# A change to a kernel

A Trainium2 kernel in Tile. Each change is traced through the code before it is run; then its result is given, and at the end why.

## The inputs

From the reference program:

~~~python
D_MODEL = 1024
BATCH = 1
SEQ = 512
DEPTH = 1
CHUNK = 64
CONV_CH = D_MODEL
CONV_WIDTH = 31
SG_WIDTH = D_MODEL
SG_HEADS = 8
SG_HEAD_DIM = SG_WIDTH // SG_HEADS
SG_BLOCK = 128
N_GROUPS = 4
EXPERTS_PER_GROUP = 8
N_EXPERTS = N_GROUPS * EXPERTS_PER_GROUP
TOP_K = 2
D_EXPERT = D_MODEL // 2
EXPERT_BLOCK = 256
IN_COLS = 2 * CONV_CH + 2 * SG_WIDTH + 2 * D_MODEL
EPS = 1e-6
DEPTH_2 = 2
N_META = 16
MIX_WIDTH = D_MODEL
ATTN_WIDTH = MIX_WIDTH // 2
CONV_WIDTH_2 = MIX_WIDTH - ATTN_WIDTH
HEAD_DIM = 64
N_Q_HEADS = ATTN_WIDTH // HEAD_DIM
N_KV_HEADS = 2
GROUP = N_Q_HEADS // N_KV_HEADS
KV_WIDTH = N_KV_HEADS * HEAD_DIM
CONV_GROUPS = 8
CONV_K = 3
WINDOW = 128
BLOCK = 128
LEAD_PAD = BLOCK - N_META
ROPE_THETA = 500000.0
ROT_DIM = HEAD_DIM // 4
D_FF = 4 * D_MODEL
IN_WIDTH = ATTN_WIDTH + 2 * KV_WIDTH + 3 * CONV_WIDTH_2
_drawn_inputs = setup_inputs
def setup_inputs(seed=0):
    out = dict(first_inputs(seed))
    for name, value in second_inputs(seed + 1).items():
        if name != "x":
            out[name + "_2"] = value
    return out
def setup_inputs(seed=0):
    import zlib
    import numpy as np
    out = dict(_drawn_inputs(seed))
    spreads = {}
    factors = {'sg_ln_g': 8.712,
     'b_sg': 18.482,
     'b_router_group': 50.854,
     'b_router_expert': 31.675,
     'sinks_2': 8.0,
     'conv_b': 3.312,
     'conv_ln_g': 5.864,
     'conv_ln_b': 6.898,
     'b_conv_out': 2.813,
     'sg_ln_b': 23.046,
     'b_sg_out': 3.339,
     'b_out': 3.79,
     'norm_ffn_g': 5.009}
    for name, (base, spread) in spreads.items():
        noise = np.random.default_rng([zlib.crc32(name.encode()), seed]).standard_normal(out[name].shape)
        drawn = base * np.exp(spread * noise) if base else spread * noise
        out[name] = __import__('jax').numpy.asarray(drawn.astype(out[name].dtype))
    for name, factor in factors.items():
        out[name] = (out[name] * factor).astype(out[name].dtype)
    return out
~~~

## The kernel

This version passes the check below. Parts that the changes do not touch are left out, as marked.

~~~python
from collections import deque
from contextlib import ExitStack
import numpy as np
import concourse.bacc as _bacc
import concourse.bass as bass
import concourse.tile as tile
from concourse import mybir
from concourse.bass import ds
from concourse.bass_utils import run_bass_kernel_spmd
F32 = mybir.dt.float32
F32R = mybir.dt.float32r
BF16 = mybir.dt.bfloat16
# ... lines 13 to 16 left out
PSUM = bass.MemoryType.PSUM
D = 1024
KC = 8
T = 512
NT = 4
EPS = 1e-6
TAPS = 31
UNIT = 1024
NE = 32
# ... lines 26 to 31 stand in the diff
        for name, w in spec:
            self.at[name] = (n, w)
            n += w
        self.n = n
# ... lines 36 to 42 stand in the diff
    ("g4", 4), ("e8", 8), ("sort", 32), ("cap", 32), ("off", 1), ("pid", 1), ("p64", 1),
])
C2 = Cols([("pre", 8), ("post", 8), ("mpre", 8), ("mpost", 8), ("ag", 4), ("cg", 4), ("cw", 12)])
class Stream:
    def __init__(self, nc, raw, parts, ahead):
        self.nc, self.raw, self.parts, self.ahead = nc, raw, parts, ahead
        self.todo, self.ready, self.split = deque(), deque(), 0
    def plan(self, *sources):
        self.todo.extend((s, True) for s in sources)
    def plan_raw(self, *sources):
        self.todo.extend((s, False) for s in sources)
    def _emit(self):
        nc = self.nc
        src, cut = self.todo.popleft()
        src = src() if callable(src) else src
        w = self.raw.tile([128, UNIT], F32, tag="raw", name="raw")
        nc.sync.dma_start(w, src)
        if not cut:
            self.ready.append((w, None))
            return
        hi = self.parts.tile([128, UNIT], F32R, tag="whi", name="whi")
        lo = self.parts.tile([128, UNIT], F32R, tag="wlo", name="wlo")
        nc.scalar.activation(hi, w, AF.Copy)
# ... lines 66 to 71 stand in the diff
        if u[1] is not None:
            self.split -= 1
        return u
    def prefetch(self, n):
        while self.todo and (not self.ready or self.split < n and len(self.ready) - self.split < 6):
            self._emit()
class Kernel:
    def __init__(self, tc, a, dbg=None):
        self.tc, self.nc, self.a, self.dbg = tc, tc.nc, a, dbg or {}
        self.bg = deque()
    def run_bg(self, n):
        while n > 0 and self.bg:
            n -= self.bg.popleft()()
    def split(self, hi, lo, src):
        self.nc.scalar.activation(hi, src, AF.Copy)
        self.nc.vector.tensor_tensor(lo, src, hi.bitcast(F32), op=ALU.subtract)
    def mm3(self, out, whi, wlo, xhi, xlo, first, last):
        mm = self.nc.tensor.matmul
        mm(out, whi, xhi, start=first, stop=False)
        mm(out, whi, xlo, start=False, stop=False)
        mm(out, wlo, xhi, start=False, stop=last)
    def dense(self, ps, x, w=None):
        hi, lo = w or self.ws.get()
        for k in range(KC):
            s = slice(k * 128, (k + 1) * 128)
            self.mm3(ps, hi[:, s], lo[:, s], x[k][0], x[k][1], k == 0, k == KC - 1)
    def mm3x(self, out, shi, slo, whi, wlo, first, last):
        mm = self.nc.tensor.matmul
        mm(out, shi, whi, start=first, stop=False)
        mm(out, shi, wlo, start=False, stop=False)
        mm(out, slo, whi, start=False, stop=last)
    def rstd_cols(self, ps, r, tiles, acc, mean):
        nc = self.nc
        for i, (o, n) in enumerate(tiles):
            nc.tensor.matmul(ps[:n, i:i + 1], acc[:, o:o + n], mean, start=True, stop=True)
        for s in self.runs(tiles):
            n = tiles[s.start][1]
            nc.scalar.activation(r[:n, s], ps[:n, s], AF.Sqrt, bias=self.eps[:n])
            nc.vector.reciprocal(r[:n, s], r[:n, s])
    @staticmethod
    def runs(tiles):
        s = 0
        while s < len(tiles):
            e = s
            while e < len(tiles) and tiles[e][1] == tiles[s][1]:
                e += 1
            yield slice(s, e)
            s = e
    def diag(self, out, r, tiles):
        for i, (o, n) in enumerate(tiles):
            self.nc.vector.tensor_scalar(out[:n, o:o + n], self.ident[:n, :n], r[:n, i:i + 1], None, op0=ALU.mult)
    def bcast(self, ps, r, diag, tiles):
        self.diag(diag, r, tiles)
        self.nc.tensor.matmul(ps, self.ones, diag, start=True, stop=True)
# ... lines 126 to 132 stand in the diff
        self.mean = pool.tile([128, 128], F32, name="mean")
        nc.vector.memset(self.mean, 1.0 / D)
        self.eps = pool.tile([128, 1], F32, name="eps")
        nc.vector.memset(self.eps, EPS)
# ... lines 137 to 147 stand in the diff
    def col(self, name, i):
        o, _ = C1.at[name]
        return self.c1[:, o + i:o + i + 1]
    TT = [(i * 128, 128) for i in range(NT)]
    def chunk(self, name, dt=F32):
        return self.ck.tile([128, T], dt, tag="ck", bufs=39, name=name)
    def bank(self, name, shape=(128, T)):
# ... lines 155 to 367 stand in the diff
        wr = rp.tile([128, KC, 4 + NE], F32, name="wr")
        nc.sync.dma_start(wr, self.a["wr"])
        x = []
        for c in range(KC):
            x.append(self.chunk("x0"))
            nc.sync.dma_start(x[c], self.a["xT"][c])
        acc, hg = self.chunk("acc"), [None] * KC
        tok = rt.tile([128, NT, D], F32, name="tok")
        pl = [self.bank("pl") for _ in range(NT)]
        def tokens(c):
# ... lines 378 to 380 left out
            p = self.bank("pt")
# ... lines 382 to 384 left out
        for c in range(KC):
# ... lines 386 to 389 left out
            nc.vector.tensor_scalar(hg[c], x1[c], self.col("g_ffn", c), None, op0=ALU.mult)
            if c == 0:
                nc.scalar.activation(acc, x1[c], AF.Square)
            else:
                sq = self.chunk("sq")
# ... lines 395 to 398 left out
                nc.scalar.activation(rp.tile([128, 1], F32, name="warm"), self.eps, AF.Sqrt)
        tokens(KC - 1)
        return acc, tok, pl
    def warm(self, n):
        p = self.bank("warm")
        for _ in range(n):
            self.nc.tensor.matmul(p.rearrange("p (a b) -> p a b", a=4), self.ones_b,
                                  self.ones_b[:, None, :].to_broadcast([128, 4, 128]), start=True, stop=True)
    def router(self, acc, tok, pl, rp):
        nc, a = self.nc, self.a
        V, tt = nc.vector, nc.vector.tensor_tensor
# ... lines 410 to 413 left out
        def first(name, vals, m, iota, n):
# ... lines 415 to 425 left out
        nc.sync.dma_start(br, bass.AP(tensor=a["br"].tensor, offset=a["br"].offset, ap=[[0, 128], [1, n]]))
        pr, r = self.bank("pr"), new("r", NT)
        self.rstd_cols(pr, r, self.TT, acc, self.mean[:, :1])
        L = new("L", NT, n)
        for t in range(NT):
            V.scalar_tensor_tensor(L[:, t], pl[t][:, :n], r[:, t:t + 1], br, op0=ALU.mult, op1=ALU.add)
        hh, hl = [[None] * 2 for _ in range(NT)], [[None] * 2 for _ in range(NT)]
# ... lines 433 to 436 left out
        self.hh, self.hl = hh, hl
# ... lines 438 to 442 left out
        gl, el = L[:, :, 0:4], L[:, :, 4:n].rearrange("p t (g e) -> p t g e", g=4)
        gm = new("gm", NT)
        V.tensor_reduce(gm, gl, op=ALU.max, axis=AX.X)
# ... lines 446 to 449 left out
        tt(m4, el, og[:, :, :, None].to_broadcast([128, NT, 4, 8]), op=ALU.mult)
# ... lines 451 to 453 left out
        V.tensor_reduce(v1, e8, op=ALU.max, axis=AX.X)
        o1 = first("e1", e8, v1, self.cst("e8"), 8)
        V.scalar_tensor_tensor(e8, o1, -3.0e38, e8, op0=ALU.mult, op1=ALU.add)
        V.tensor_reduce(v2, e8, op=ALU.max, axis=AX.X)
        o2 = first("e2", e8, v2, self.cst("e8"), 8)
        A = []
        for i, o in enumerate((o1, o2)):
            A.append(new(f"A{i}", NT, 4, 8))
            tt(A[i], og[:, :, :, None].to_broadcast([128, NT, 4, 8]), o[:, :, None, :].to_broadcast([128, NT, 4, 8]),
               op=ALU.mult)
        A = [t.rearrange("p t g e -> p t (g e)") for t in A]
# ... lines 465 to 470 stand in the diff
            o = pk[:, t * NE:(t + 1) * NE]
            for s in range(t):
                nc.tensor.matmul(o, self.ones_b, Ab[:, s], start=s == 0, stop=False)
            nc.tensor.matmul(o, self.tri_b, Ab[:, t], start=t == 0, stop=True)
        pn = self.bank("pn")
# ... lines 476 to 550 left out
        def keys_rows(i):
            pb, kb = self.bank("pb"), self.chunk("keyb")
# ... lines 553 to 572 left out
        def begin():
            self.xg, self.onehot = {}, {}
            self.setup(0)
            self.warm(8)
            lower(0)
            lower(1)
            self.gather(0, 0, 1, 2, 3)
            order()
            weights()
            self.gather(0, 4, 5)
            self.gather(0, 6, 7)
# ... lines 584 to 597 left out
    def steps(groups):
        out, due = [], None
        for g, blocks in enumerate(groups):
            for b, ps in enumerate(blocks):
# ... lines 602 to 605 left out
                due = ("down", g, b, 0)
        return out + [due]
    def expert_units(self):
        we, nc = self.a["we"], self.nc
        state = {}
        def src(p, j):
            def get():
                if p < NSTAT:
                    return we[p, j]
                if p not in state:
                    state[p] = nc.sync.value_load(self.eoi[0:1, p:p + 1], min_val=0, max_val=NE - 1)
                return we[ds(state[p], 1), j].rearrange("o p n -> (o p) n")
# ... lines 618 to 624 left out
    def setup(self, g):
        blocks, table = self.groups[g], self.rwp if g else self.rw
        nb = len(blocks)
        P = []
# ... lines 629 to 639 left out
        self.xg[g] = [[self.chunk("xg", F32R) for _ in range(4)] for _ in blocks]
        self.onehot[g] = P
    def gather(self, g, *cs):
        blocks, P = self.groups[g], self.onehot[g]
        n = 128 * len(blocks)
        pg = [self.bank("pg") for _ in cs]
        for s, src in enumerate((self.hh, self.hl)):
# ... lines 647 to 656 left out
    def experts(self, x1, rp, rest):
        nc, ws = self.nc, self.ws
        V, mm = nc.vector, nc.tensor.matmul
        groups, xg, onehot = self.groups, self.xg, self.onehot
# ... lines 661 to 746 left out
        class Spread:
            def __init__(self):
                self.pieces, self.left, self.credit = deque(), 1, 0.0
            def put(self, pieces, slots, wait):
                self.pieces.extend(pieces)
                self.left, self.credit, self.wait = slots, 0.0, wait
# ... lines 753 to 764 left out
        def slot(n=1):
            gathers.slot(n)
            combines.slot(n)
        def later(batch):
            if batch:
                combines.run(99)
                combines.put([lambda c=c: combine(batch, c) for c in range(KC)], 32, 4)
        rest = deque(rest)
        batch, prev = [], None
        steps = self.steps(groups)
# ... lines 775 to 812 left out
        V, mm = nc.vector, nc.tensor.matmul
        tt, ts, stt = V.tensor_tensor, V.tensor_scalar, V.scalar_tensor_tensor
# ... lines 815 to 898 left out
    MID = 272
# ... lines 900 to 903 left out
        return self.p2.tile([128, 2, 512], F32, tag="mm", bufs=3, name=name)
    def b2(self, name):
        return self.p2.tile([128, 512], F32, tag="b", bufs=2, name=name)
# ... lines 907 to 917 left out
    def products(self, units, outs, x, hook=None, order=range(KC)):
        mm = self.nc.tensor.matmul
        for n, k in enumerate(order):
            if hook:
                hook(n)
            s = slice(k * 128, (k + 1) * 128)
            for (hi, lo), parts in zip(units, outs):
                for i, (w, xi) in enumerate(((hi, 0), (hi, 1), (lo, 0))):
                    for o, cols in parts:
                        mm(o, w[:, s], x[k][xi][:, cols], start=n == 0 and i == 0, stop=n == KC - 1 and i == 2)
# ... lines 928 to 933 left out
        u, ps = self.ws.get(), self.pair("p")
# ... lines 935 to 949 left out
        us, ps = [self.ws.get(2) for _ in range(3)], [self.pair("p") for _ in range(3)]
# ... lines 951 to 971 left out
        us, ps = [self.ws.get(2 - i) for i in range(3)], [self.pair("p") for _ in range(3)]
# ... lines 973 to 992 left out
        def __init__(self, k, mean, meta, cols=None):
            self.k, self.mean, self.meta, self.cols = k, mean, meta, cols
            self.acc = [k.c2.tile([128, k.MID], F32, tag="acc", bufs=4, name="acc") for _ in range(2)]
# ... lines 996 to 1008 left out
            sq = k.c2.tile([128, k.MID], F32, tag="sq", bufs=2, name="sq")
# ... lines 1010 to 1016 left out
            pr, r = k.b2("pr"), k.c2.tile([128, 4], F32, tag="r", bufs=6, name="r")
# ... lines 1018 to 1031 left out
        def diag(self, hf, r, tiles):
            k, nc = self.k, self.k.nc
            self.d[hf] = d = k.c2.tile([128, k.MID], F32, tag="d", bufs=2, name="d")
            for i, (o, n) in enumerate(tiles):
                o -= hf * k.MID
                nc.vector.tensor_scalar(d[:n, o:o + n], k.ident[:n, :n], r[:n, i:i + 1], None, op0=ALU.mult)
# ... lines 1038 to 1051 left out
                t = k.c2.tile([128, 4], F32, tag="pw", bufs=4, name="pw")
# ... lines 1053 to 1063 left out
                t = [k.c2.tile([128, 4], F32, tag="pw", bufs=4, name="pw") for _ in range(2)]
# ... lines 1065 to 1073 left out
        o, _ = C2.at[name]
# ... lines 1075 to 1082 left out
    def block2(self, h, out):
        nc, a = self.nc, self.a
        V = nc.vector
        tt, ts, stt = V.tensor_tensor, V.tensor_scalar, V.scalar_tensor_tensor
# ... lines 1087 to 1091 left out
        mean = self.mean[:, :1]
# ... lines 1093 to 1104 left out
        of, op = C1.at["g_fin"][0], C2.at["pre"][0]
        tt(gg, self.c1[:, of:of + KC], self.c2t[:, 0, op:op + KC], op=ALU.mult)
        aa = []
        sx, sg = self.chunk2("sx"), self.chunk2("sg")
# ... lines 1109 to 1130 left out
        us, ps = [self.ws.get(2 - i) for i in range(3)], [self.pair("p") for _ in range(3)]
        self.products(us, [self.parts(p, True) for p in ps], aa, first)
        squares(KC - 1)
        early = []
# ... lines 1135 to 1144 left out
            pr, r = self.b2("pr"), self.c2.tile([128, 3, 5], F32, name="rf")
# ... lines 1146 to 1171 left out
        for l in range(2):
# ... lines 1173 to 1285 left out
            def tile(t):
                u = Tile()
                u.nq, u.q0 = 128, NM + t * 128
                u.k0 = 0 if t == 0 else u.q0 - 128
                u.ncol = 144 if t == 0 else 256
                u.m0 = 256 - u.ncol
                own = vtok[:, t * 128:t * 128 + 128]
                if t == 0:
                    u.blocks = [(0, NM, vmeta), (NM, 128, own)]
                else:
                    u.blocks = [(0, 128, vtok[:, t * 128 - 128:t * 128]), (128, 128, own)]
                return u
# ... lines 1298 to 1377 left out
            def gated(i, hf, p, c):
                tt(yB[i + 1][:, c], p, yB[i + 1][:, c], op=ALU.mult)
                cb.add(hf, yB[i + 1][:, c])
                if (hf, i) == (0, 1):
                    ca.stats(1)
                if (hf, i) == (1, 0):
                    ca.spread(1)
                    attn_outs(1)
            def conv_out(hf):
                c = self.half(meta, hf)
                def weighted(n):
                    f = yB[n - 4][:, c]
                    if hf == 0:
                        ys[n] = self.hl2("y")
                    stt(f, f, col("cg", n - 4), cb.pb[hf], op0=ALU.mult, op1=ALU.mult)
                    act(ys[n][0][:, c], f, AF.Copy)
                def lower(n):
                    tt(ys[n][1][:, c], yB[n - 4][:, c], ys[n][0][:, c].bitcast(F32), op=ALU.subtract)
                return range(4, KC), weighted, lower
# ... lines 1397 to 1411 left out
            def added(o, chain, gain, dst, pre):
                def make(hf):
                    cols = self.half(meta, hf)
                    def normed(c):
                        stt(o[c][:, cols], o[c][:, cols], col(gain, c), chain.pb[hf], op0=ALU.mult, op1=ALU.mult)
# ... lines 1417 to 1428 left out
            sq, hid, ff = Chain(mean, meta), [], []
            early = []
# ... lines 1431 to 1434 left out
            pw = None
            for qt in range(4):
# ... lines 1437 to 1445 left out
                for c in range(len(hid), KC):
                    p, view = self.dense2(am, meta)
                    t, hl = self.chunk2("t"), self.hl2("h")
# ... lines 1449 to 1453 left out
                for c in range(KC if qt < 3 else 5):
# ... lines 1455 to 1463 left out
                    if qt == 2 and c == 0:
                        pw = sq.powers()
# ... lines 1466 to 1473 left out
            if last:
                def put(make):
                    def out_(hf):
                        order, normed, plus = make(hf)
# ... lines 1478 to 1488 left out
            else:
                aa, early = [None] * KC, []
# ... lines 1491 to 1500 left out
def units_dense(w):
    k, m = w.shape
    return w.reshape(k // 128, 128, m // 128, 128).transpose(2, 1, 0, 3).reshape(m // 128, 128, k)
# ... lines 1504 to 1507 left out
def interleave(a, b):
    k, m = a.shape
    return np.stack([a.reshape(k, m // 128, 128), b.reshape(k, m // 128, 128)], axis=2).reshape(k, 2 * m)
# ... lines 1511 to 1516 left out
    on = (d < 16)[:, None]
# ... lines 1518 to 1527 left out
def shape_consts():
    p, rows = np.arange(128), lambda v: np.broadcast_to(np.asarray(v), (128, len(v)))
    e = np.arange(NE)
    v = {
# ... lines 1532 to 1536 left out
        "cap": rows(np.where((e >= NSTAT) & (e < NSTAT + NHEAVY), 128, 64)),
        "off": np.where((p >= 32) & (p < 64), 32, 0)[:, None], "pid": p[:, None], "p64": p[:, None] % 64 + KEY * (p[:, None] // 64),
    }
    return np.concatenate([v[n] for n in CS.at], axis=1).astype(np.float32)
def pack(i):
    f = lambda n: np.asarray(i[n], dtype=np.float32)
    w_in, b_in = f("w_in")[0], f("b_in")[0]
    blocks = [w_in[:, j * D:(j + 1) * D] for j in range(6)]
    bb = [b_in[j * D:(j + 1) * D] for j in range(6)]
    cols = lambda v: v.reshape(-1, 128).T
    o = {}
    o["xT"] = np.ascontiguousarray(f("x")[0].T.reshape(KC, 128, T))
    o["cs"] = shape_consts()
    vals = {
        "g_mix": cols(f("norm_mix_g")[0]), "b_a1": cols(bb[0]), "b_a2": cols(bb[1]), "b_u": cols(bb[2]),
        "b_ga": cols(bb[4]), "b_gb": cols(bb[5]), "conv_b": cols(f("conv_b")[0]),
# ... lines 1553 to 1568 stand in the diff
    o["br"] = np.concatenate([f("b_router_group")[0], f("b_router_expert")[0]])[None]
    gate, up, dn = f("w_expert_gate")[0], f("w_expert_up")[0], f("w_expert_down")[0]
    we = np.empty((NE, 12, 128, UNIT), np.float32)
    for j, w in ((0, gate), (1, up)):
        we[:, j:8:2] = w.reshape(NE, 4, 2, 128, 512).transpose(0, 1, 3, 2, 4).reshape(NE, 4, 128, UNIT)
    we[:, 8:] = dn.reshape(NE, 4, 128, D)
    o["we"] = we
    heads = np.concatenate([np.arange(n * 64, n * 64 + 64) for n in HEADS])
    o["rope"], o["rot"], o["mask"] = rope_consts()
    o["metaT"] = f("meta_tokens_2").T.reshape(KC, 128, 16)
    o["sinks"] = f("sinks_2")[:, HEADS]
    c2, w2 = [], []
    for l in range(2):
# ... lines 1582 to 1586 left out
        c2.append(np.concatenate([v[n] for n in C2.at], axis=1))
        w = f("w_in_2")[l]
        wq, wk, wv, wb, wc, wh = np.split(w, [512, 640, 768, 1280, 1792], axis=1)
        w2.append(units_dense(np.concatenate([wk, wv, wq[:, heads], interleave(wc, wh), wb], axis=1)))
        wo = f("w_out_2")[l]
        w2.append(units_dense(np.concatenate([wo[:512][heads], wo[512:]], axis=0)))
        up, dn = f("w_up_2")[l], f("w_down_2")[l]
        for qt in range(4):
            w2.append(units_dense(up[:, qt * D:(qt + 1) * D]))
            w2.append(units_dense(dn[qt * D:(qt + 1) * D]))
    o["c2"], o["w2"] = np.stack(c2, axis=1), np.concatenate(w2)
    return {k: np.ascontiguousarray(v) for k, v in o.items()}
def body(tc, a):
    nc = tc.nc
    with ExitStack() as es:
        k = Kernel(tc, a)
        cp = es.enter_context(tc.tile_pool(name="cp", bufs=1))
        raw = es.enter_context(tc.tile_pool(name="raw", bufs=8))
# ... lines 1605 to 1611 stand in the diff
        h = [cp.tile([128, Kernel.N2], F32, tag=f"h{c}", name=f"h{c}") for c in range(KC)]
        x2 = [t[:, Kernel.NM:] for t in h]
        for c in range(KC):
            nc.gpsimd.dma_start(h[c][:, :Kernel.NM], a["metaT"][c])
        nc.gpsimd.dma_start(k.c2t, a["c2"])
        with ExitStack() as e1:
            k.ck = e1.enter_context(tc.tile_pool(name="ck", bufs=1))
            k.ps = e1.enter_context(tc.tile_pool(name="ps", bufs=1, space=PSUM))
# ... lines 1620 to 1626 stand in the diff
                with tc.tile_pool(name="rp", bufs=1, side="right", reuse_waits="tile") as rp:
                    k.experts(x2, rp, rest)
                with tc.tile_pool(name="ro", bufs=1, side="right", reuse_waits="tile") as ro:
                    k.overflow(x2, ro)
        k.c2 = es.enter_context(tc.tile_pool(name="c2", bufs=1, reuse_waits="tile"))
        k.p2 = es.enter_context(tc.tile_pool(name="p2", bufs=1, space=PSUM, reuse_waits="tile"))
        k.block2(h, a["out"])
def kernel(**inputs):
# ... lines 1635 to 1637 left out
    a["out"] = nc.dram_tensor("out_0", [KC, 128, T], F32, kind="ExternalOutput").ap()
# ... lines 1639 to 1641 left out
    return np.ascontiguousarray(r.results[0]["out_0"].reshape(D, T).T)[None]
~~~

## The check

Each version is built for the chip and then run in the instruction-level simulator with its race detector on. The run must end, and the outputs must be finite and agree with the reference within bounds. A version can fail by a data race, a semaphore race, a deadlock, NaN or inf, wrong values, a read of memory that it has not written, or a refusal by the build. The simulator fills memory that was never written with NaN and refuses most reads of bytes that still belong to an earlier tile. Tile gives a tile its slot at its first write; tiles of one tag take their slots in the order in which the code first writes them, while other ready work may be reordered; a deadlock over slots is found when the kernel is built.

## Change 1, to the kernel above

~~~diff
--- before.py
+++ after.py
@@ -26,6 +26,8 @@
 NSTAT = 2
 NHEAVY = 6
 KEY = 1024
+EARLY = 3
+STEP = 0.64
 class Cols:
     def __init__(self, spec):
         self.at, n = {}, 0
@@ -36,7 +38,7 @@
 C1 = Cols([
     ("g_mix", 8), ("b_a1", 8), ("b_a2", 8), ("b_u", 8), ("b_ga", 8), ("b_gb", 8),
     ("conv_b", 8), ("cln_g", 8), ("cln_b", 8), ("b_co", 8), ("b_so", 8), ("b_out", 8),
-    ("g_ffn", 8), ("g_fin", 8), ("conv_w", 8 * TAPS),
+    ("g_ffn", 8), ("g_fin", 8), ("g_sg", 8), ("conv_w", 8 * TAPS),
 ])
 CS = Cols([
     ("ident", 128), ("tri", 128), ("ii", 64), ("eye32", 32), ("iota64", 64), ("iota128", 128), ("iota32", 32),
@@ -66,6 +68,27 @@
         nc.vector.tensor_tensor(lo, w, hi.bitcast(F32), op=ALU.subtract)
         self.ready.append((hi, lo))
         self.split += 1
+    def begin(self, n, parts, loads):
+        self.first = [self.todo.popleft()[0] for _ in range(n)]
+        loads, m = deque(loads), UNIT // parts
+        w = [self.raw.tile([128, UNIT], F32, tag="raw", name="raw") for _ in range(n)]
+        for s in self.first:
+            self.ready.append((self.parts.tile([128, UNIT], F32R, tag="whi", name="whi"),
+                               self.parts.tile([128, UNIT], F32R, tag="wlo", name="wlo")))
+            self.split += 1
+        self.cuts = deque()
+        for j in range(parts):
+            for i in range(n):
+                s = slice(j * m, j * m + m)
+                self.nc.sync.dma_start(w[i][:, s], self.first[i][:, s])
+                self.cuts.append((w[i], self.ready[i], s))
+                for _ in range(KC // parts // n):
+                    loads.popleft()()
+    def cut(self, n):
+        for _ in range(n):
+            w, (hi, lo), s = self.cuts.popleft()
+            self.nc.scalar.activation(hi[:, s], w[:, s], AF.Copy)
+            self.nc.vector.tensor_tensor(lo[:, s], w[:, s], hi[:, s].bitcast(F32), op=ALU.subtract)
     def get(self, ahead=None):
         self.prefetch(1 + (self.ahead if ahead is None else ahead))
         u = self.ready.popleft()
@@ -126,7 +149,6 @@
     def consts(self, pool):
         nc, a = self.nc, self.a
         self.cs = pool.tile([128, CS.n], F32, name="cs")
-        nc.scalar.dma_start(self.cs, a["cs"])
         self.ident = self.cst("ident")
         self.ones = pool.tile([128, 128], F32, name="ones")
         nc.vector.memset(self.ones, 1.0)
@@ -137,11 +159,12 @@
         self.ones_b = pool.tile([128, 128], BF16, name="ones_b")
         nc.vector.memset(self.ones_b, 1.0)
         self.tri_b = pool.tile([128, 128], BF16, name="tri_b")
-        nc.vector.tensor_copy(self.tri_b, self.cst("tri"))
         self.cp = pool
         self.c1 = pool.tile([128, C1.n], F32, name="c1")
-        nc.scalar.dma_start(self.c1, a["c1"])
         self.c2t = pool.tile([128, 2, C2.n], F32, name="c2t")
+    def load_consts(self, name, *cols):
+        s = slice(*(cols or (None,)))
+        self.nc.sync.dma_start(getattr(self, name)[:, s], self.a[name][:, s])
     def cst(self, name, n=None):
         o, w = CS.at[name]
         return self.cs[:, o:o + (n or w)]
@@ -155,213 +178,316 @@
         return self.ps.tile(list(shape), F32, tag="bank", bufs=8, name=name)
     def block1(self, x1):
         nc, tc, a, ws = self.nc, self.tc, self.a, self.ws
-        chunk, bank, aux = self.chunk, self.bank, self.bank
+        chunk, bank, col = self.chunk, self.bank, self.col
+        tt, ts, stt, act = nc.vector.tensor_tensor, nc.vector.tensor_scalar, nc.vector.scalar_tensor_tensor, nc.scalar.activation
+        mm = nc.tensor.matmul
+        bg, due, state = deque(), [], {"credit": 0.0}
+        def spend(us):
+            state["credit"] -= us
+        def tick(us=STEP):
+            state["credit"] = min(state["credit"] + us, 2.0)
+            for e in list(due):
+                e[0] -= 1
+                if e[0] <= 0:
+                    due.remove(e)
+                    e[1]()
+            while bg and state["credit"] > 0:
+                us, f = bg.popleft()
+                spend(us)
+                f()
+        def later(steps, f):
+            due.append([steps, f])
+        def unit():
+            spend(1.13)
+            return ws.get()
+        def products(ps, x, tail=0):
+            w = [unit() for _ in ps]
+            steps = [(i, k) for k in range(KC - tail) for i in range(len(ps))] if not tail else \
+                [(i, k) for i in range(len(ps)) for k in range(KC - tail)]
+            steps += [(i, k) for i in range(len(ps)) for k in range(KC - tail, KC)]
+            for i, k in steps:
+                s = slice(k * 128, (k + 1) * 128)
+                self.mm3(ps[i], w[i][0][:, s], w[i][1][:, s], x[k][0], x[k][1], k == 0, k == KC - 1)
+                tick()
         with ExitStack() as es:
             rp = es.enter_context(tc.tile_pool(name="rp1", bufs=1, side="right", reuse_waits="tile"))
             def tmp(name, dt=F32):
-                return rp.tile([128, T], dt, tag="tmp", bufs=4, name=name)
+                return rp.tile([128, T], dt, tag="tmp", bufs=5, name=name)
             def small(name):
                 return rp.tile([128, NT], F32, tag="small", bufs=4, name=name)
-            x = []
-            for c in range(0, KC, 2):
-                xc = chunk("x0"), chunk("x0")
-                for i in range(2):
-                    nc.sync.dma_start(xc[i], a["xT"][c + i])
-                x += xc
-            acc = tmp("acc")
+            act(rp.tile([128, 1], F32, name="early"), self.eps, AF.Sqrt)
+            self.warm(22)
+            self.load_consts("c1", 0, 8)
+            ws.begin(2, 2, [lambda c=c: nc.sync.dma_start(x1[c], a["xT"][c]) for c in range(KC)])
+            self.load_consts("cs")
+            self.load_consts("c1", 8, C1.n)
+            xg, xn, acc = [], [], tmp("acc")
             for c in range(KC):
-                if c == 0:
-                    nc.scalar.activation(acc, x[c], AF.Square)
-                else:
-                    sq = tmp("sq")
-                    nc.scalar.activation(sq, x[c], AF.Square)
-                    nc.vector.tensor_tensor(acc, acc, sq, op=ALU.add)
-            pr, r = aux("pr"), small("r")
-            self.rstd_cols(pr, r, self.TT, acc, self.mean[:, :1])
-            diag, pb = tmp("diag"), aux("pb")
-            self.bcast(pb, r, diag, self.TT)
-            xn = []
-            for c in range(KC):
-                n = tmp("xn")
-                nc.vector.scalar_tensor_tensor(n, x[c], self.col("g_mix", c), pb, op0=ALU.mult, op1=ALU.mult)
-                hl = chunk("xnh", F32R), chunk("xnl", F32R)
+                if c % 4 == 0:
+                    ws.cut(2)
+                hi, lo = chunk("gh", F32R), chunk("gl", F32R)
+                act(hi, x1[c], AF.Copy, scale=col("g_mix", c))
+                stt(lo, x1[c], col("g_mix", c), hi.bitcast(F32), op0=ALU.mult, op1=ALU.subtract)
+                xg.append((hi, lo))
+            sq = tmp("sq")
+            act(sq, x1[0], AF.Square)
+            for c in range(1, KC):
+                last, sq = sq, tmp("sq")
+                act(sq, x1[c], AF.Square)
+                tt(acc, last if c == 1 else acc, sq, op=ALU.add)
+            rsb = chunk("rsb")
+            def rms():
+                pr, r = bank("pr"), small("r")
+                self.rstd_cols(pr, r, self.TT, acc, self.mean[:, :1])
+                diag = tmp("diag")
+                self.diag(diag, r, self.TT)
+                later(4, lambda: rms_rows(diag))
+            def rms_rows(diag):
+                pb = bank("pb")
+                mm(pb, self.ones, diag, start=True, stop=True)
+                act(rsb, pb, AF.Copy)
+                bg.extend((1.3, lambda c=c: normed(c)) for c in range(KC))
+                bg.append(first.pop())
+            def normed(c):
+                n, hl = tmp("xn"), (chunk("xnh", F32R), chunk("xnl", F32R))
+                stt(n, x1[c], col("g_mix", c), rsb, op0=ALU.mult, op1=ALU.mult)
                 self.split(*hl, n)
                 xn.append(hl)
+            wst = rp.tile([128, 8, 128], F32, name="wst")
             rows = {}
-            for i, n in enumerate(("b_v", "ln_g", "ln_b", "b_sg")):
-                for h in range(2):
-                    rows[n, h] = chunk("row")
-                    nc.scalar.dma_start(rows[n, h], bass.AP(
-                        tensor=a["rows"].tensor, offset=a["rows"].offset + i * D + h * T, ap=[[0, 128], [1, T]]))
-            wst = rp.tile([128, 8, 128], F32, name="wst")
-            nc.scalar.dma_start(wst, a["wsT"])
-            nc.gpsimd.memset(wst[64:128, :, 0:64], 0.0)
             ypad = TAPS - 1
-            A, y = [], []
+            A, y = [None] * KC, x1
+            def padded(name):
+                return rp.tile([128, T + ypad], F32, tag="A", bufs=KC, name=name)
             def tap(c, i):
                 s = A[c][:, i:i + T]
                 w = self.c1[:, C1.at["conv_w"][0] + c * TAPS + i:][:, :1]
                 if i == 0:
-                    y.append(x1[c])
-                    nc.vector.tensor_scalar(y[c], s, w, self.col("conv_b", c), op0=ALU.mult, op1=ALU.add)
+                    act(y[c], s, AF.Identity, bias=col("conv_b", c), scale=w)
                 else:
-                    nc.vector.scalar_tensor_tensor(y[c], s, w, y[c], op0=ALU.mult, op1=ALU.add)
-                return 1
-            def add_acc(dst, src):
-                nc.vector.tensor_tensor(dst, dst, src, op=ALU.add)
-                return 1
-            s1 = chunk("s1")
+                    stt(y[c], s, w, y[c], op0=ALU.mult, op1=ALU.add)
+            def sum_y(c):
+                if c == 1:
+                    state["s1"] = tmp("s1")
+                tt(state["s1"], y[0] if c == 1 else state["s1"], y[c], op=ALU.add)
+            def taps(c):
+                for i in range(TAPS):
+                    bg.append((0.66 if i else 0.05, lambda c=c, i=i: tap(c, i)))
+                if c:
+                    bg.append((0.6, lambda c=c: sum_y(c)))
+            def gate_a(c, p2):
+                sg = tmp("sg")
+                act(sg, p2, AF.Sigmoid, bias=col("b_a2", c))
+                return sg
+            def gated(c, p1, sg):
+                A[c] = padded("A")
+                nc.gpsimd.memset(A[c][:, :ypad], 0.0)
+                stt(A[c][:, ypad:], p1, col("b_a1", c), sg, op0=ALU.add, op1=ALU.mult)
+            def scaled(p):
+                t = tmp("t")
+                tt(t, p, rsb, op=ALU.mult)
+                return t
+            first = []
             for c in range(KC):
                 p2, p1 = bank("p"), bank("p")
-                self.dense(p2, xn)
-                sg = tmp("sg")
-                nc.scalar.activation(sg, p2, AF.Sigmoid, bias=self.col("b_a2", c))
-                self.run_bg(5)
-                self.dense(p1, xn)
-                ac = rp.tile([128, T + ypad], F32, tag="A", bufs=KC, name="A")
-                nc.gpsimd.memset(ac[:, :ypad], 0.0)
-                nc.vector.scalar_tensor_tensor(ac[:, ypad:], p1, self.col("b_a1", c), sg, op0=ALU.add, op1=ALU.mult)
-                A.append(ac)
-                for i in range(TAPS):
-                    self.bg.append(lambda c=c, i=i: tap(c, i))
-                if c == 0:
-                    self.bg.append(lambda: nc.vector.tensor_copy(s1, y[0]) and 1)
+                if c < EARLY:
+                    if c == 1:
+                        later(2, rms)
+                    if c == 0:
+                        products([p2, p1], xg)
+                    else:
+                        products([p2], xg)
+                        products([p1], xg)
+                    def early(c=c, p2=p2, p1=p1):
+                        sg = gate_a(c, scaled(p2))
+                        gated(c, scaled(p1), sg)
+                        taps(c)
+                    (bg if c else first).append((1.9, early))
+                    if c == EARLY - 1:
+                        while len(xn) < KC:
+                            spend(bg[0][0])
+                            bg.popleft()[1]()
                 else:
-                    self.bg.append(lambda c=c: add_acc(s1, y[c]))
-                self.run_bg(5)
+                    products([p2], xn)
+                    sg = gate_a(c, p2)
+                    products([p1], xn)
+                    spend(0.66)
+                    gated(c, p1, sg)
+                    taps(c)
+                if c == 2:
+                    nc.sync.dma_start(wst, a["wsT"])
+                    nc.gpsimd.memset(wst[64:128, :, 0:64], 0.0)
+            ones_r = rp.tile([2, 128], F32R, name="ones_r")
+            act(ones_r, self.ones[:2], AF.Copy)
+            for h in range(2):
+                def row(i, n=1):
+                    return bass.AP(tensor=a["rows"].tensor, offset=a["rows"].offset + i * D + h * T, ap=[[0, n], [1, T]])
+                b, lo = chunk("bv")[:2], chunk("bvl", F32R)[:2]
+                nc.sync.dma_start(b, row(0, 2))
+                rows["v", h] = chunk("bvh", F32R)[:2]
+                self.split(rows["v", h], lo, b)
+                nc.gpsimd.dma_start(rows["v", h][1:2], lo[1:2])
+                spend(0.6)
+                for i in (1, 2):
+                    rows[i, h] = chunk("sgr")[:2]
+                    nc.vector.memset(rows[i, h], 1.0)
+                    nc.sync.dma_start(rows[i, h][i - 1:i], row(i))
             v = [[None] * 2 for _ in range(NT)]
-            st = [rp.tile([128, 2, 6], F32, tag="st", bufs=NT, name="st") for _ in range(NT)]
+            st = rp.tile([128, NT, 2, 6], F32, name="st")
             for h in range(2):
                 pv = [bank("pv") for _ in range(NT)]
                 for q in range(4):
-                    hi, lo = ws.get()
+                    hi, lo = unit()
                     for kk in range(2):
                         k, s = 2 * q + kk, slice(kk * 512, kk * 512 + 512)
                         for t in range(NT):
-                            ts = slice(t * 128, t * 128 + 128)
-                            xh, xl = xn[k][0][:, ts], xn[k][1][:, ts]
-                            nc.tensor.matmul(pv[t], xh, hi[:, s], start=k == 0, stop=False)
-                            nc.tensor.matmul(pv[t], xh, lo[:, s], start=False, stop=False)
-                            nc.tensor.matmul(pv[t], xl, hi[:, s], start=False, stop=k == KC - 1)
-                    self.run_bg(5)
+                            o = slice(t * 128, t * 128 + 128)
+                            xh, xl = xn[k][0][:, o], xn[k][1][:, o]
+                            mm(pv[t], xh, hi[:, s], start=k == 0, stop=False)
+                            mm(pv[t], xh, lo[:, s], start=False, stop=False)
+                            mm(pv[t], xl, hi[:, s], start=False, stop=False)
+                            if k == KC - 1:
+                                mm(pv[t], ones_r, rows["v", h], start=False, stop=True)
+                        tick(4 * STEP)
                 for t in range(NT):
-                    vt = chunk("v")
-                    nc.vector.tensor_tensor(vt, pv[t], rows["b_v", h], op=ALU.add)
-                    nc.scalar.activation(vt, vt, AF.Gelu)
-                    v[t][h] = vt
-            def ln_v(t):
+                    v[t][h] = chunk("v")
+                    act(v[t][h], pv[t], AF.Gelu)
+            def v_stats(t):
                 for h in range(2):
-                    nc.vector.bn_stats(st[t][:, h], v[t][h])
-                mv = rp.tile([128, 2], F32, tag="mv", bufs=NT, name="mv")
-                nc.vector.bn_aggr(mv, st[t])
-                sd = small("sd")
-                nc.scalar.activation(sd[:, :1], mv[:, 1:2], AF.Sqrt, bias=self.eps)
-                nc.vector.reciprocal(sd[:, :1], sd[:, :1])
+                    nc.vector.bn_stats(st[:, t, h], v[t][h])
+            mv = rp.tile([128, NT, 2], F32, name="mv")
+            sd, nm = small("sd"), small("nm")
+            def v_scale():
+                for t in range(NT):
+                    nc.vector.bn_aggr(mv[:, t], st[:, t])
+                act(sd, mv[:, :, 1], AF.Sqrt, bias=self.eps)
+                nc.vector.reciprocal(sd, sd)
+                stt(nm, mv[:, :, 0], -1.0, sd, op0=ALU.mult, op1=ALU.mult)
+            def v_norm(t):
                 for h in range(2):
-                    nc.vector.tensor_scalar(v[t][h], v[t][h], mv[:, 0:1], sd[:, :1], op0=ALU.subtract, op1=ALU.mult)
-                    nc.vector.tensor_tensor(v[t][h], v[t][h], rows["ln_g", h], op=ALU.mult)
-                    nc.vector.tensor_tensor(v[t][h], v[t][h], rows["ln_b", h], op=ALU.add)
-                return 8
+                    act(v[t][h], v[t][h], AF.Identity, bias=nm[:, t:t + 1], scale=sd[:, t:t + 1])
+            def sg_bias():
+                for h in range(2):
+                    pw = bank("pw")
+                    mm(pw[0:1], self.ones[:, 0:1], wst[:, 4 * h:4 * h + 4].rearrange("p h q -> p (h q)"), start=True, stop=True)
+                    act(rows[2, h][0:1], pw[0:1], AF.Copy)
+            sgb = [chunk("sgb") for _ in range(2)]
+            def sg_rows(i):
+                pw = bank("pw")
+                for h in range(4):
+                    o = slice(h * 128, h * 128 + 128)
+                    mm(pw[:, o], rows[1, i][:, o], rows[2, i][:, o], start=True, stop=True)
+                act(sgb[i], pw, AF.Copy)
             u = []
             for c in range(KC):
                 p = bank("p")
-                self.dense(p, xn)
+                products([p], xn)
                 uc = chunk("u")
-                nc.scalar.activation(uc, p, AF.Gelu, bias=self.col("b_u", c))
+                act(uc, p, AF.Gelu, bias=col("b_u", c))
                 u.append(uc)
-                if c % 2 == 0:
-                    ln_v(c // 2)
+                if c < NT:
+                    spend(1.2)
+                    v_stats(c)
+                    if c == NT - 1:
+                        spend(1.0)
+                        v_scale()
                 else:
-                    self.run_bg(8)
-            s = []
-            gb0 = bank("p")
-            self.dense(gb0, xn)
-            def gate_b(c, p):
-                g = tmp("gb")
-                nc.scalar.activation(g, p, AF.Sigmoid, bias=self.col("b_gb", c))
-                return g
-            g0 = gate_b(0, gb0)
-            for h in range(KC):
-                p = aux("psg")
+                    v_norm(c - NT)
+                if c == 4:
+                    sg_bias()
+                if c > 5:
+                    sg_rows(c - 6)
+            s = [None] * KC
+            def head(h):
+                p, sv = bank("psg"), tmp("sv")
                 for t in range(NT):
-                    nc.tensor.matmul(p[:, t * 128:(t + 1) * 128], v[t][h // 4][:, (h % 4) * 128:(h % 4) * 128 + 128],
-                                     wst[:, h, :], start=True, stop=True)
-                sv = tmp("sv")
-                nc.vector.tensor_tensor(
-                    sv.rearrange("p (t q) -> p t q", t=NT), p.rearrange("p (t q) -> p t q", t=NT),
-                    rows["b_sg", h // 4][:, None, (h % 4) * 128:(h % 4) * 128 + 128].to_broadcast([128, NT, 128]), op=ALU.add)
-                nc.vector.tensor_tensor(sv, sv, u[h], op=ALU.mult)
-                hl = chunk("sh", F32R), chunk("sl", F32R)
-                self.split(*hl, sv)
-                s.append(hl)
+                    mm(p[:, t * 128:(t + 1) * 128], v[t][h // 4][:, (h % 4) * 128:(h % 4) * 128 + 128],
+                       wst[:, h, :], start=True, stop=True)
+                spend(1.9 - 0.85)
+                stt(sv.rearrange("p (t q) -> p t q", t=NT), p.rearrange("p (t q) -> p t q", t=NT), col("g_sg", h),
+                    sgb[h // 4][:, None, (h % 4) * 128:(h % 4) * 128 + 128].to_broadcast([128, NT, 128]),
+                    op0=ALU.mult, op1=ALU.add)
+                tt(sv, sv, u[h], op=ALU.mult)
+                s[h] = chunk("sh", F32R), chunk("sl", F32R)
+                self.split(*s[h], sv)
             mixb = []
-            for c in range(KC):
-                if c:
-                    p = bank("p")
-                    self.dense(p, xn)
-                    g = gate_b(c, p)
-                    self.run_bg(6)
+            def gate_b(c):
+                p = bank("p")
+                products([p], xn)
+                mixb.append(chunk("gb") if c < 6 else padded("gb")[:, :T])
+                act(mixb[c], p, AF.Sigmoid, bias=col("b_gb", c))
+            def sg_out(c):
+                p = bank("p")
+                products([p], s)
+                spend(0.66)
+                stt(mixb[c], p, col("b_so", c), mixb[c], op0=ALU.add, op1=ALU.mult)
+            for c in range(4):
+                gate_b(c)
+                head(2 * c)
+                head(2 * c + 1)
+            for c in range(4):
+                gate_b(c + 4)
+                sg_out(c)
+            for c in range(4, KC):
+                sg_out(c)
+            yn = []
+            def cn_mean():
+                state["mu"] = bank("mu")
+                mm(state["mu"], self.mean, state["s1"], start=True, stop=True)
+                for f in [(0.7, lambda c=c: cn_sub(c)) for c in range(KC)]:
+                    bg.append(f)
+            def cn_sub(c):
+                tt(y[c], y[c], state["mu"], op=ALU.subtract)
+                sq = tmp("sq")
+                act(sq, y[c], AF.Square)
+                if c == 0:
+                    state["sq"] = sq
                 else:
-                    g = g0
-                p = bank("p")
-                self.dense(p, s)
-                m = chunk("mixb")
-                nc.vector.scalar_tensor_tensor(m, p, self.col("b_so", c), g, op0=ALU.add, op1=ALU.mult)
-                mixb.append(m)
-                self.run_bg(6)
-            yn = [None] * KC
-            state = {}
-            def cn_mean():
-                state["mu"] = aux("mu")
-                nc.tensor.matmul(state["mu"], self.mean, s1, start=True, stop=True)
-                return 1
-            def cn_sub(c):
-                nc.vector.tensor_tensor(y[c], y[c], state["mu"], op=ALU.subtract)
-                if c == 0:
-                    state["acc"] = chunk("acc2")
-                    nc.scalar.activation(state["acc"], y[c], AF.Square)
-                else:
-                    sq = tmp("sq")
-                    nc.scalar.activation(sq, y[c], AF.Square)
-                    nc.vector.tensor_tensor(state["acc"], state["acc"], sq, op=ALU.add)
-                return 2
+                    spend(0.6)
+                    if c == 1:
+                        state["acc"] = tmp("acc2")
+                    tt(state["acc"], state["sq"] if c == 1 else state["acc"], sq, op=ALU.add)
+                if c == KC - 1:
+                    later(3, cn_rstd)
             def cn_rstd():
-                pr, r = aux("pr"), small("r")
+                pr, r = bank("pr"), small("r")
                 self.rstd_cols(pr, r, self.TT, state["acc"], self.mean[:, :1])
                 diag = tmp("diag")
-                state["r"] = aux("pb")
-                self.bcast(state["r"], r, diag, self.TT)
-                return 2
+                self.diag(diag, r, self.TT)
+                later(4, lambda: cn_rows(diag))
+            def cn_rows(diag):
+                state["r"] = bank("pb")
+                mm(state["r"], self.ones, diag, start=True, stop=True)
+                for f in [(1.3, lambda c=c: cn_out(c)) for c in range(KC)]:
+                    bg.append(f)
             def cn_out(c):
-                nc.vector.tensor_tensor(y[c], y[c], state["r"], op=ALU.mult)
-                nc.scalar.activation(y[c], y[c], AF.Silu, bias=self.col("cln_b", c), scale=self.col("cln_g", c))
-                yn[c] = chunk("yh", F32R), chunk("yl", F32R)
+                tt(y[c], y[c], state["r"], op=ALU.mult)
+                act(y[c], y[c], AF.Silu, bias=col("cln_b", c), scale=col("cln_g", c))
+                yn.append((chunk("yh", F32R), chunk("yl", F32R)))
                 self.split(*yn[c], y[c])
-                return 2
-            self.bg.append(cn_mean)
-            for c in range(KC):
-                self.bg.append(lambda c=c: cn_sub(c))
-            self.bg.append(cn_rstd)
-            for c in range(KC):
-                self.bg.append(lambda c=c: cn_out(c))
+            bg.append((0.0, lambda: later(2, cn_mean)))
             ga = []
             for c in range(KC):
                 p = bank("p")
-                self.dense(p, xn)
-                g = chunk("ga")
-                nc.scalar.activation(g, p, AF.Sigmoid, bias=self.col("b_ga", c))
-                ga.append(g)
-                self.run_bg(7)
-            self.run_bg(10 ** 6)
+                products([p], xn)
+                ga.append(chunk("ga"))
+                act(ga[c], p, AF.Sigmoid, bias=col("b_ga", c))
+            while bg or due:
+                state["credit"] = 1.0
+                tick()
             mix = []
+            def conv_out(c, p):
+                stt(ga[c], p, col("b_co", c), ga[c], op0=ALU.add, op1=ALU.mult)
+                tt(mixb[c], mixb[c], ga[c], op=ALU.add)
+                mix.append((chunk("mh", F32R), chunk("ml", F32R)))
+                self.split(*mix[c], mixb[c])
+            p = [bank("p") for _ in range(3)]
+            products(p, yn)
             for c in range(KC):
-                p = bank("p")
-                self.dense(p, yn)
-                nc.vector.scalar_tensor_tensor(ga[c], p, self.col("b_co", c), ga[c], op0=ALU.add, op1=ALU.mult)
-                nc.vector.tensor_tensor(mixb[c], mixb[c], ga[c], op=ALU.add)
-                hl = chunk("mh", F32R), chunk("ml", F32R)
-                self.split(*hl, mixb[c])
-                mix.append(hl)
+                if c > 2:
+                    p.append(bank("p"))
+                    products(p[c:], yn)
+                conv_out(c, p[c])
         return mix
     def mixed(self, x1, mix, rp, rt):
         nc = self.nc
@@ -465,6 +591,7 @@
         As, Ab = new("As", NT, NE), new("Ab", NT, NE, dt=BF16)
         tt(Ab, A[0], A[1], op=ALU.add)
         tt(As, A[0], A[1], op=ALU.add)
+        V.tensor_copy(self.tri_b, self.cst("tri"))
         self.warm(42)
         pk = self.bank("pk")
         for t in range(NT):
@@ -1553,16 +1680,18 @@
         "cln_g": cols(f("conv_ln_g")[0]), "cln_b": cols(f("conv_ln_b")[0]),
         "b_co": cols(f("b_conv_out")[0]), "b_so": cols(f("b_sg_out")[0]), "b_out": cols(f("b_out")[0]),
         "g_ffn": cols(f("norm_ffn_g")[0]), "g_fin": cols(f("norm_final_g")),
+        "g_sg": cols(f("sg_ln_g")[0]),
         "conv_w": f("conv_w")[0].reshape(TAPS, KC, 128).transpose(2, 1, 0).reshape(128, -1),
     }
     o["c1"] = np.concatenate([vals[n] for n in C1.at], axis=1)
-    o["rows"] = np.stack([bb[3], f("sg_ln_g")[0], f("sg_ln_b")[0], f("b_sg")[0].reshape(-1)])
+    o["rows"] = np.stack([bb[3], f("sg_ln_b")[0], f("b_sg")[0].reshape(-1)])
     o["wsT"] = f("w_sg")[0].transpose(2, 0, 1)
     o["w1"] = np.concatenate([
         units_dense(interleave(blocks[1], blocks[0])),
         units_rows(blocks[3], 512),
         units_dense(blocks[2]),
-        units_dense(interleave(blocks[5], f("w_sg_out")[0])),
+        units_dense(blocks[5][:, :4 * 128]), units_dense(interleave(blocks[5][:, 4 * 128:], f("w_sg_out")[0][:, :4 * 128])),
+        units_dense(f("w_sg_out")[0][:, 4 * 128:]),
         units_dense(blocks[4]), units_dense(f("w_conv_out")[0]), units_dense(f("w_out")[0]),
     ])
     o["wr"] = np.concatenate([f("w_router_group")[0], f("w_router_expert")[0]], axis=1).reshape(KC, 128, -1).transpose(1, 0, 2)
@@ -1605,7 +1734,7 @@
         parts = es.enter_context(tc.tile_pool(name="parts", bufs=5))
         es.enter_context(tc.manual_schedule())
         k.consts(cp)
-        k.ws = Stream(nc, raw, parts, 2)
+        k.ws = Stream(nc, raw, parts, 3)
         k.ws.plan(*[a["w1"][i] for i in range(a["w1"].shape[0])])
         k.expert_units()
         k.ws.plan(*[a["w2"][i] for i in range(a["w2"].shape[0])])
@@ -1620,7 +1749,6 @@
             mix = k.block1(x2)
             with tc.tile_pool(name="rs", bufs=1, side="right", reuse_waits="tile") as rs:
                 with tc.tile_pool(name="rt", bufs=1, side="right", reuse_waits="tile") as rt:
-                    k.ws.ahead = 3
                     acc, tok, pl = k.mixed(x2, mix, rs, rt)
                     begin, rest = k.router(acc, tok, pl, rs)
                     begin()
~~~

### Trace

1. Hunks in order.
- Constants `EARLY = 3`, `STEP = 0.64`; `STEP` is emission pacing.
- `C1` gains `g_sg` (8 columns) before `conv_w`; `pack` fills it.
- `Stream.begin`/`cut`: two weight units loaded in halves; tags `raw` (8), `whi`, `wlo` (5).
- `consts` loses the `cs` and `c1` loads and the `tri_b` copy; `load_consts` added.
- `block1` rewritten: x loaded into `x1`, tags `ck` (39), `bank` (8), `tmp` (4 to 5), `A` (8, also used for two gates), bias by matmul, new `sgb`.
- `router`: `tri_b` copy placed before the `pk` matmuls.
- `pack`: `rows` drops to 3 rows; `w1` order changed.
- `Stream` ahead 2 to 3 from the start.

2. Constants. `c1[:, 0:8]` (`g_mix`) loads first, then `cs`, then `c1[:, 8:]`. All three are traced before any reader. `tri_b` is written just ahead of `matmul(o, self.tri_b, ...)`. Closed.

3. `begin(2, 2, loads)`: m = 512, and `KC // parts // n` = 2 loads per (j, i), so 4 × 2 = 8 loads. Cuts are (w0,s0), (w1,s0), (w0,s1), (w1,s1); `cut(2)` at c=0 and c=4 writes all four before `products`. Slots: the first `get` prefetches to split 4, so live units are 0..3; the second emits unit 4, giving 5 of 5. Later gets reuse slots of units whose readers are already traced. With `products(p, yn)` on three units: gets emit up to u+3, u+4, u+5. That is six units u..u+5 against `bufs=5`.

4. Does step 3's last count close a cycle? Unit u+5's `nc.scalar.activation(hi, w, AF.Copy)` needs the slot of unit u, released after u's matmuls, which are traced later. Split before the first get is 3 (the previous get filled to 4 and popped one): ready u, u+1, u+2. Get 1 emits u+3, get 2 u+4, get 3 u+5. So u+5 waits on unit u's matmuls. With `tail=0`, `steps` is k-major over i, so unit u's last matmul is at k=7. Those matmuls read `yn` and units u..u+2, all traced before the blocked copy, and banks p[0..2]. The banks' earlier readers (`ga` sigmoids, `cn_out`) also precede it, after `while bg or due`. `tick()` inside has empty queues. The TensorE work needs nothing behind the blocked copy, so it stalls only. Closed.

5. Is `x1` overwritten before it is read? `y = x1`; `tap(c, 0)` writes `y[c]`. `rms` is set at c=1 by `later(2, rms)`, `rms_rows` fires 4 ticks later, at tick 6 of c=1. `early(0)` sits in `first` and joins `bg` behind the eight `normed`. `early(1)` is appended after c=1's products, so behind them too. `bg` is FIFO, so all `normed(c)` read x before any tap, and `rsb` is written before any `scaled`. The mixer reloads `xT` itself. Closed.

6. Banks in the early phase. Tile calls: warm, p2/p1 (c=0), p2/p1 (c=1), pr, pb, p2/p1 (c=2). warm, pr and pb are freed quickly; six p tiles at most stay live, under 8. c=3 writes need c=0's banks or freed ones. Free slots are 8 − 6 = 2, enough for c=3; `gate_a(3)` and `gated(3)` free them directly. `early(2)` waits in `bg` behind 31 taps of c=0 if `early(0)` ran before c=2 ended. Credit: c=1 has about 10 ticks × 0.64 less 1.13, about 4 `normed`; c=2 gives 10.2 − 2.3, the remaining 4 plus `early(0)`, possibly `early(1)`. `early(2)` then queues behind taps(0), about 20 credit, roughly three trips of about 7.3. It runs near c=5 or c=6, or near c=8 if taps(1) precede it. It holds 2 banks; `pv` needs 4. Total 6, which fits.

7. Tap order and `s1`. Order of `taps` appends: taps(0) at c=2, taps(1) around c=2 or 3, then direct `taps(3)`, `taps(4)`... while `early(2)` is still queued, so taps(2) comes after taps(3). `sum_y(1)` creates `s1` and must precede `sum_y(3)`. `early(1)` directly follows `early(0)` in `bg`; it runs at the latest during c=3's 16 ticks, before `taps(3)` at c=3's end. A sum is order-free otherwise. `A` tag: first writes out of index order are harmless.

8. `A` slots: eight `A` tiles plus `padded("gb")` for c=6, 7, whose sigmoid needs A tiles released. Total tap credit is 8 × 20 = 160. Earned by gate_b(6): c=3..7 about 36; v phase 16 ticks of 2.56 less 1.13 per unit, the balance capped at 2.0, about 30; u phase about 25; gates about 30. More than 100, so at least four tap sets are traced earlier, and two slots are free. Closed.

9. `tmp` with 5 slots: `s1` lives long; `acc` dies at `rms`. In `cn_sub`: s1 freed after `cn_mean`; `state["sq"]`, `acc2`, `sq` make 3. In `early`: t, sg, t plus s1 make 4. If `early(2)` ran while `sg` is held across `products([p1], xn)`: sg, s1, t, sg', t'; the first t is released by its sigmoid. At most 5. `state["mu"]` is read after `later(2, cn_mean)`, which is queued behind every `sum_y`, as `early(2)` ran long before.

10. `ck` with 39 slots. Early: xg 16 + rsb + xn 16 = 33; xg freed after c=2. Rows: bv, bvh, bvl, 2 sgr per half; the 4 sgr persist. v phase: xn 16 + 4 + v 8 = 28. `sgb` 2, first written at c=6, 7. u phase: bvh freed, so 16 + 4 + 8 + 8 u + 2 = 38 at c=7 (`sg_rows(0)` at c=6 frees two, so 36; then 34). Heads: xn 16, v 8, u 8, sgb 2 = 34. gate_b(0) 35; head0 frees u0 before the split, +2: 36; head1 37; gb1 38; head2: u2 freed 37, +2 = 39; head3: its matmuls free v[t][0] (4), so 35 − 1 + 2 = 36, sgb0 freed 35. gb2 36, 37, 38; gb3 39; head6: −1 = 38, +2 = 40? Recount: after head5, xn 16, v 4, u 2, sgb 1, s 12, gb 3 = 38. gb3 makes 39. head6 frees u6 (38), `sh` 39, `sl` 40.

11. Can `sl` of head 6 get a slot? `rsb` is already counted free. Releases pending: v[t][1] after head7's matmuls. These read v, `wst` and a `psg` bank, on TensorE with no matmul ahead depending on `s[6]` (`sg_out` comes later). The bank has free slots. So v frees without VectorE, and the subtract stalls only, provided the builder accepts a slot freed by later-traced work. That is the same condition as step 4. Afterwards: xn 16, s 16, gb 6 = 38 at gate_b(5); gates 6 and 7 use `A`. In the ga phase: xn 16, mixb 6, ga 8 = 30, plus `yn` up to 16. `cn_out` timing matters: remaining taps are about 20 credit after sg_out, the ga phase earns about 32, then `cn_sub` costs 10, so `cn_out` starts near the last gate. xn frees after c=7's matmuls. Few yn tiles fit the 9 spare slots; tight but plausible.

12. Numbers. `rows["v"]` row 0 = hi, row 1 = lo through the GpSimd cast DMA, which the Trainium skill, DMA: Bandwidth & Descriptors, ties to that engine; ones_r sums them. `rows[1]` = (ln_b; 1), `rows[2]` = (Σw; b_sg), so sgb[d,q] = ln_b[d]·Σw[q] + b_sg[q], with `wst` masked first. `g_sg` scales per channel partition. `w1` order gb0-3, (gb4,so0)...(gb7,so3), so4-7 matches. `lo = x·g − hi` is consistent. Four `start=True` matmuls into disjoint columns accumulate nothing.

13. Legality. Every VectorE op has at most one PSUM input; partition starts are 0 except in DMAs. Memset-then-DMA on `rows` is tracked. Space growth is a 2 KiB `tmp` slot plus small tiles; the total cannot be formed.

14. Weighing. No certain fault. The riskiest points are the slot waits of steps 4 and 11, closed because the releasing matmuls of `head(7)` and `products(p, yn)` need nothing behind the stalled writer. A build deadlock is the next most likely. The forecast is a pass.

Verdict before the run: it passes the check (chance of passing: 62 in 100).

### Result

The version passed the check.

## Why change 1 passed

A near version deadlocked:

~~~text
DeadlockException: Deadlock detected!
Tile gb_2100 (needed by I-2101, InstActivation from kernel.py::416) is waiting for a slot of tag 'ck' of pool 'ck' (bufs=39); all of that tag's slots are held by gb_1630, gb_1690, gb_1750, gb_1811, gb_1871, gb_1947, gb_2023, sh_1640, sh_1652, sh_1700, sh_1712, sh_1760, sh_1772, sh_1821, sh_1833, sl_1641, sl_1653, sl_1701, sl_1713, sl_1761, sl_1773, sl_1822, sl_1834, xnh_327, xnh_333, xnh_342, xnh_366, xnh_378, xnh_390, xnh_416, xnh_428, xnl_328, xnl_334, xnl_343, xnl_367, xnl_379, xnl_391, xnl_417, xnl_429.
[cut]
~~~

From that version to this one:

~~~diff
--- before.py
+++ after.py
@@ -258,4 +258,6 @@
             ypad = TAPS - 1
             A, y = [None] * KC, x1
+            def padded(name):
+                return rp.tile([128, T + ypad], F32, tag="A", bufs=KC, name=name)
             def tap(c, i):
                 s = A[c][:, i:i + T]
@@ -279,5 +281,5 @@
                 return sg
             def gated(c, p1, sg):
-                A[c] = rp.tile([128, T + ypad], F32, tag="A", bufs=KC, name="A")
+                A[c] = padded("A")
                 nc.gpsimd.memset(A[c][:, :ypad], 0.0)
                 stt(A[c][:, ypad:], p1, col("b_a1", c), sg, op0=ALU.add, op1=ALU.mult)
@@ -413,5 +415,5 @@
                 p = bank("p")
                 products([p], xn)
-                mixb.append(chunk("gb"))
+                mixb.append(chunk("gb") if c < 6 else padded("gb")[:, :T])
                 act(mixb[c], p, AF.Sigmoid, bias=col("b_gb", c))
             def sg_out(c):
~~~

The place where the two versions differ is the `ck` tag, `bufs=39`, in the second gate loop. The loop `for c in range(4): gate_b(c + 4); sg_out(c)` keeps all 16 `xnh`/`xnl` tiles, which the later `ga` products still read. It keeps all 16 `sh`/`sl` tiles until `sg_out(7)` ends. It keeps every `gb`, because `mixb[c]` is read again in `conv_out`.

In the near version `mixb.append(chunk("gb"))` put all eight gates in `ck`: 16 + 16 + 8 = 40. The message lists exactly 39 holders, namely 7 `gb`, 8 `sh`, 8 `sl`, 8 `xnh` and 8 `xnl`. `gb_2100`, written by the `InstActivation` at line 416, the sigmoid of `gate_b(7)`, waits for a 40th slot. The `s` tiles go only after `sg_out(7)`. Its matmuls need a weight unit whose `nc.scalar.activation(hi, w, AF.Copy)` is emitted by the `get` of `sg_out(4)`, behind the waiting sigmoid on ScalarE, so no release comes.

The rule comes from the check and the message: a tile takes its slot at its first write, and a full tag whose holders depend on the waiting write is a deadlock at build.

The line `chunk("gb") if c < 6 else padded("gb")[:, :T]` caps `ck` at 16 + 16 + 6 = 38 there. Gates 6 and 7 take `A` slots that finished taps released. The pass is a simulator result; a chip was not run.

The trace in hindsight. The forecast was right. Step 11 decided it: 38 `ck` slots, with gates 6 and 7 in `A`.

Step 10 overcounts the u phase. The tag never holds "38 at c=7": each `sg_rows` call frees its two `sgr` tiles before it writes its `sgb`, so the peak is 35 and the phase ends at 34, as the step says. Its counts for the heads are right. Step 13 is false in "partition starts are 0 except in DMAs": `nc.gpsimd.memset(wst[64:128, :, 0:64], 0.0)` starts at partition 64.

The result settles the slot waits of steps 4 and 11. The credit estimates in steps 6, 8 and 11 were guesses. Step 6 left out the 2.0 of credit already held when `rms_rows` fires, so six `normed` calls run in c=1, not about four.

To carry over. When a reordering in a Tile kernel keeps more tiles of one tag alive at once, count that tag's live tiles at each first write against `bufs`. Check that some holder can be released by work that does not wait on the new tile.
